# A change to a kernel

A Trainium2 kernel in Tile. Each change is traced through the code before it is run; then its result is given, and at the end why.

## The inputs

From the reference program:

~~~python
D_MODEL = 1024
BATCH = 1
SEQ = 256
DEPTH = 1
D_MIX = D_MODEL
ATT_HEADS = 8
HEAD_DIM = 64
D_ATT = ATT_HEADS * HEAD_DIM
D_CONV = D_MIX - D_ATT
DILATED_PATTERNS = ((128, 1), (512, 4), (2048, 16))
ROPE_THETA = 500000.0
ROT_DIM = HEAD_DIM // 4
CONV_WIDTH = 31
N_MEM = 256
XATT_HEADS = 4
XATT_HEAD_DIM = D_MODEL // XATT_HEADS
D_FF = 4 * D_MODEL
D_IN = 3 * D_ATT + 2 * D_CONV
EPS = 1e-6
NEG_INF = -1e30
DEPTH_2 = 2
D_MIX_2 = D_MODEL
DN_HEADS = 6
DN_WIDTH = DN_HEADS * HEAD_DIM
FX_HEADS = 6
FX_WIDTH = FX_HEADS * HEAD_DIM
POOL_GROUPS = 4
POOL_WIDTH = D_MIX_2 - DN_WIDTH - FX_WIDTH
POOL_GROUP_DIM = POOL_WIDTH // POOL_GROUPS
POOL_WINDOWS = (2, 4, 8, 16)
CONV_WIDTH_2 = 4
DN_CHUNK = 64
FX_BLOCK = 128
D_FF_2 = 2816
N_EXPERTS = 8
TOP_K = 2
D_FF_EXPERT = 1536
N_DENSE = (DEPTH_2 + 1) // 2
N_MOE = DEPTH_2 // 2
N_IN = 4 * DN_WIDTH + 2 * DN_HEADS + 3 * FX_WIDTH + FX_HEADS + POOL_WIDTH
F32 = jnp.float32
_drawn_inputs = setup_inputs
def setup_inputs(seed=0):
    out = dict(first_inputs(seed))
    for name, value in second_inputs(seed + 1).items():
        if name != "x":
            out[name + "_2"] = value
    return out
def setup_inputs(seed=0):
    import zlib
    import numpy as np
    out = dict(_drawn_inputs(seed))
    spreads = {}
    factors = {'norm_mix_g': 3.899,
     'conv_ln_g': 3.298,
     'conv_ln_b': 3.757,
     'norm_x_g': 8.0,
     'norm_mem_g': 8.0,
     'dn_onorm_2': 2.81,
     'fx_qnorm_2': 4.902,
     'fx_knorm_2': 7.517,
     'norm_mlp_g': 3.104}
    for name, (base, spread) in spreads.items():
        noise = np.random.default_rng([zlib.crc32(name.encode()), seed]).standard_normal(out[name].shape)
        drawn = base * np.exp(spread * noise) if base else spread * noise
        out[name] = __import__('jax').numpy.asarray(drawn.astype(out[name].dtype))
    for name, factor in factors.items():
        out[name] = (out[name] * factor).astype(out[name].dtype)
    return out
~~~

## The kernel

This version passes the check below. Parts that the changes do not touch are left out, as marked.

~~~python
import math
import numpy as np
import concourse.bass as bass
import concourse.tile as tile
from concourse import mybir
F32 = mybir.dt.float32
F32R = mybir.dt.float32r
I32 = mybir.dt.int32
AF = mybir.ActivationFunctionType
ALU = mybir.AluOpType
AX = mybir.AxisListType
PSUM = bass.MemoryType.PSUM
P = 128
T = 256
D = 1024
KD = D // P
NH1 = 8
HD = 64
NF1 = 32
XH = 4
NH2 = 6
NP2 = NH2 // 2
DF2 = 2816
NF2 = DF2 // P
NE = 8
DFE = 1536
NFE = DFE // P
CW = 31
EPS = 1e-6
BIG = 1e30
BLK = 8
def _sections():
    secs = []
    def stat(sec, name, idx, nts, nk, korder=None):
        secs.append((sec, [(name, idx, k, [(c * P, P)]) for c in nts for k in (korder or range(nk))]))
    def mov(sec, name, idx, c0, n, width, nk):
        secs.append((sec, [(name, idx, k, [(c0 + j * width, width)]) for j in range(n) for k in range(nk)]))
# ... lines 38 to 53 left out
        for n, cnt in (("dk", 3), ("fq", 3), ("fk", 3), ("dq", 3), ("dv", 3), ("dz", 3)):
# ... lines 55 to 68 left out
    blocks, where, total = [], {}, 0
# ... lines 70 to 82 left out
        where[sec] = lst
# ... lines 84 to 95 left out
        dst = flat[o:o + wd * P].reshape(P, wd)
        c = 0
        for name, idx, k, segs in b:
# ... lines 99 to 104 left out
def _fm(v):
    return np.ascontiguousarray(v.reshape(-1, P).T)
def _bc(v):
    return np.broadcast_to(v.reshape(1, -1), (P, v.size))
def _param_cols():
    cols = [("mixg", 8), ("xg", 8), ("memg", 8), ("mlpg", 8), ("fing", 8),
            ("cb", 4), ("clg", 4), ("clb", 4), ("cw", 4 * CW)]
    for l in range(2):
        cols += [(f"n1{l}", 8), (f"n2{l}", 8), (f"dc{l}", 36), (f"on{l}", 1), (f"fq{l}", 1), (f"fk{l}", 1),
                 (f"ps{l}", 2), (f"pw{l}", 128), (f"dt{l}", 6), (f"al{l}", 6), (f"fb{l}", 6)]
    cols += [("rt", 64), ("n2b", D)]
    off, o = {}, 0
    for n, w in cols:
        off[n] = (o, w)
        o += w
    return off, o
# ... lines 121 to 123 left out
    def put(name, v):
        o, w = off[name]
        a[:, o:o + w] = v
# ... lines 127 to 148 left out
    put("n2b", _bc(inp["norm2_2"][1]))
    return a
NC1 = 1536
NBR = 18 + 768
def _const_cols():
    cols = [("qc", 256), ("qs", 256), ("kc", 256), ("ks", 256), ("lm", 512), ("id", 128), ("tri", 256), ("dm", 128),
            ("tu", 128), ("su", 128), ("io", 256), ("md", 128), ("mt", 128), ("eye", 256), ("rc", 512), ("lt", 64)]
    cols += [("br", 18 + 768)]
    off, o = {}, 0
    for n, w in cols:
        off[n] = (o, w)
        o += w
    return off, o
def _consts():
    off, n = _const_cols()
    a = np.zeros((P, n), np.float32)
    def put(name, v):
        o, w = off[name]
        a[:, o:o + w] = v
# ... lines 168 to 174 left out
    c[:half], c[half:2 * half] = cos, cos
    s[:half], s[half:2 * half] = -sin, sin
    c, s = np.concatenate([c, c]), np.concatenate([s, s])
    put("qc", c * HD ** -0.5)
    put("qs", s * HD ** -0.5)
    put("kc", c)
    put("ks", s)
    i = np.arange(T)[:, None]
    j = np.arange(T)[None, :]
    d = np.abs(i - j)
    cnt = np.zeros((T, T))
    for window, dil in ((128, 1), (512, 4), (2048, 16)):
        cnt += (d % dil == 0) & (d // dil <= window // (2 * dil))
    lm = np.where(cnt > 0, np.log(np.maximum(cnt, 1)), -BIG)
    put("lm", lm.reshape(2, P, T).transpose(1, 0, 2).reshape(P, 2 * T))
    r = np.arange(P)[:, None]
    q = np.arange(P)[None, :]
# ... lines 192 to 198 left out
    put("mt", (r // 32 == q // 32) & (r // 16 < q // 16))
    put("eye", np.broadcast_to(np.eye(16).reshape(1, 256), (P, 256)))
    one = np.zeros((P, 18))
    sel = np.zeros((P, 6, P))
    for part in (0, 32):
        one[part:part + 18] = np.eye(18)
        for cc in range(3):
            for jj in range(2):
                sel[part + 2 * cc + jj, cc, 64 * jj:64 * jj + 64] = 1
                sel[part + 6 + 2 * cc + jj, 3 + cc, 64 * jj:64 * jj + 64] = 1
    put("br", np.concatenate([one, sel.reshape(P, 768)], 1))
    rc = np.zeros((P, 2, T))
    for g, w in enumerate((2, 4, 8, 16)):
        rc[64 * (g % 2):64 * (g % 2) + 64, g // 2] = 1.0 / np.minimum(np.arange(1, T + 1), w)
# ... lines 213 to 216 left out
class _Stream:
    def __init__(self, nc, dram, raws, hi, lo, piece=1024):
        _, self.where, self.info, _ = _plan()
        self.nc, self.dram, self.raws, self.pools, self.piece = nc, dram, raws, (hi, lo), piece
        self.n, self.tiles, self.tag = 0, {}, ""
    def load(self, b):
# ... lines 223 to 226 left out
        raw = ring.tile([P, BLK * P], F32, tag="raw", name=f"raw{self.tag}{b}")
        hi = self.pools[0].tile([P, BLK * P], F32R, tag="whi", name=f"whi{self.tag}{b}")
        lo = self.pools[1].tile([P, BLK * P], F32R, tag="wlo", name=f"wlo{self.tag}{b}")
# ... lines 230 to 234 left out
        self.tiles[b] = (hi, lo)
    def take(self, sec):
        for b, o, w in self.where[sec]:
            if b not in self.tiles:
                self.load(b)
            hi, lo = self.tiles[b]
            yield hi[:, o:o + w], lo[:, o:o + w]
def emit(tc, xT, memT, wts, params, consts, out, tap=None):
    nc = tc.nc
    from contextlib import ExitStack
    es = ExitStack()
    def pool(name, bufs=1, space=None, st=None):
        kw = {} if space is None else {"space": space}
        return (st or es).enter_context(tc.tile_pool(name=name, bufs=bufs, **kw))
    cp = pool("cp")
# ... lines 250 to 253 left out
    psD = pool("psD", 3, PSUM)
    psF = pool("psF", 2, PSUM)
    uid = [0]
    def nm(s):
        uid[0] += 1
        return f"{s}_{uid[0]}"
    def tl(p, shape, tag, dt=F32, bufs=None):
        kw = {} if bufs is None else {"bufs": bufs}
        return p.tile(shape, dt, tag=tag, name=nm(tag), **kw)
    def bank(which=None):
        return tl(which or psD, [P, 512], "bank")
    V, S, G, PE = nc.vector, nc.scalar, nc.gpsimd, nc.tensor
    def mm(o, l, r, start=True, stop=True, **kw):
        PE.matmul(o, l, r, start=start, stop=stop, **kw)
    sets = {"E": "exp_and_others", "L": "natural_log_exp_and_others", "S": "silu_and_others"}
# ... lines 269 to 271 left out
    def act_set(new):
        if acts["set"] == new:
            return
        pre = S.preload_act_table_set(sets[new]).ins
        for name in acts["used"]:
            tc.add_manual_dep(pre, name, order, reason="table set")
        acts.update(set=new, pre=pre, used=[])
    def actv(o, i, func, **kw):
        need = serves.get(func)
        if need and (acts["set"] or "-") not in need:
            act_set(need[-1])
        ins = S.activation(o, i, func, **kw).ins
        if need and not acts.get("off"):
            tc.add_manual_dep(ins, acts["pre"].name, order, reason="table set")
            acts["used"].append(ins.name)
    def tt(o, a, b, op, eng=None):
        (eng or V).tensor_tensor(out=o, in0=a, in1=b, op=op)
    def stt(o, a, s, b, op0, op1):
        V.scalar_tensor_tensor(out=o, in0=a, scalar=s, in1=b, op0=op0, op1=op1)
    def ttr(o, a, b, op0, op1, init, acc):
        V.tensor_tensor_reduce(out=o, in0=a, in1=b, op0=op0, op1=op1, scale=1.0, scalar=init, accum_out=acc)
    poff, pn = _param_cols()
    coff, cn = _const_cols()
    pn -= D
    pm = cp.tile([P, pn], F32, name="pm")
    cn -= NBR
    cs = cp.tile([P, cn - NC1], F32, name="cs")
    br = cp.tile([64, NBR], F32R, name="br")
    cs1 = [None]
    def pr(name, a=0, n=None):
        o, w = poff[name]
        return pm[:, o + a:o + (w if n is None else a + n)]
    def cst(name, a=0, n=None):
        o, w = coff[name]
        buf = cs1[0] if o < NC1 else cs
        o -= 0 if o < NC1 else NC1
        return buf[:, o + a:o + (w if n is None else a + n)]
    W = _Stream(nc, wts, [wraw], whi, wlo)
# ... lines 310 to 319 left out
    ones = cp.tile([P, P], F32, name="ones")
    G.memset(ones, 1.0)
    bones = cp.tile([P, P], F32, name="bones")
# ... lines 323 to 325 left out
    pz = [cp.tile([P, 4, P], F32, name=f"pz{c}") for c in range(3)]
    for t in pz:
        G.memset(t, 0.0)
    eps = cp.tile([P, 1], F32, name="eps")
    G.memset(eps, EPS)
    ln8 = cp.tile([P, 1], F32, name="ln8")
    G.memset(ln8, -math.log(8.0))
    ident = cst("id")
    def split(src, hi, lo):
        S.copy(hi, src)
        tt(lo, src, hi.bitcast(F32), ALU.subtract)
    def rsqrt_from(ps, scale, n, tag="rs", bias=None, bufs=3):
        w = tl(sm, [P, n], "lnt" if n == T else "lns")
        actv(w, ps, AF.Ln, bias=eps, scale=scale)
        r = tl(sm, [P, n], tag, bufs=bufs)
        actv(r, w, AF.Exp, bias=0.0 if bias is None else bias, scale=-0.5)
        return r
    def to_cols(r):
        ps = bank(psF)
        for t in range(2):
            PE.transpose(ps[:, t * P:(t + 1) * P], r[:, t * P:(t + 1) * P], ident)
        c = tl(sm, [P, 2], "rcol", bufs=2)
        V.tensor_copy(c, ps[:, 0:T:P])
        return c
    class Norm:
        def __init__(self, g, pe=False):
            self.g, self.pe = g, bank(psF) if pe else None
            self.hi, self.lo, self.acc = [None] * KD, [None] * KD, None
        def chunk(self, c, src, extra=None):
# ... lines 355 to 367 left out
            else:
                a = tl(sm, [P, T], "sqa", bufs=2)
                tt(a, self.acc, sq, ALU.add)
                self.acc = a
        def finish(self, cols=False):
            ps = self.pe
            if ps is None:
                ps = bank(psF)
                mm(ps[:, :T], ones, self.acc)
            self.rstd = rsqrt_from(ps[:, :T], 1.0 / D, T, "rstd", bufs=2)
        def cols(self):
            self.rcol = to_cols(self.rstd)
        def col(self, t):
            return self.rcol[:, t:t + 1]
    def dense_s(sec, hi, lo, nk, evac, nts, hook=None, it=None):
        it = it or W.take(sec)
        for nt in nts:
            ps = bank(psA)[:, :T]
            for k in range(nk):
                wh, wl = next(it)
                mm(ps, wh, hi[k], k == 0, False)
                mm(ps, wh, lo[k], False, False)
                mm(ps, wl, hi[k], False, k == nk - 1)
            evac(nt, ps)
            if hook:
                hook()
        return it
    def dense_m(sec, hi, lo, nk, width, evac, n, hook=None):
# ... lines 396 to 409 left out
    def mids(p, n):
        return ([tl(p, [P, T], f"mhi{c}", F32R) for c in range(n)],
                [tl(p, [P, T], f"mlo{c}", F32R) for c in range(n)])
# ... lines 413 to 415 left out
    with ExitStack() as st:
        at = pool("b1", 1, st=st)
        cs1[0] = at.tile([P, NC1], F32, name="cs1")
# ... lines 419 to 427 left out
        def ev_ag(nt, ps):
            c = nt // 2
            if nt % 2 == 0:
                a = tl(at, [P, T], "ahalf", bufs=2)
                stt(a, ps, 0.5, n1.rstd, ALU.mult, ALU.mult)
                ahalf[c] = a
            else:
                g = tl(at, [P, T], "gate", bufs=2)
                tt(g, ps, n1.rstd, ALU.mult)
                th = tl(at, [P, T], "gth", bufs=2)
                actv(th, g, AF.Tanh, scale=0.5)
                stt(upad[c][:, 15:15 + T], th, 1.0, ahalf[c], ALU.add, ALU.mult)
        dense_s("ag", n1.hi, n1.lo, KD, ev_ag, range(8))
        nc.sync.dma_start(out=cs1[0], in_=consts[:, :NC1])
        nc.sync.dma_start(out=cs, in_=consts[:, NC1:cn])
        brf = at.tile([64, NBR], F32, name="brf")
        nc.sync.dma_start(out=brf, in_=consts[:64, cn:])
        G.tensor_copy(br, brf)
        act_set("L")
        cacc = [tl(at, [P, T], f"cacc{c}") for c in range(4)]
        def conv_steps():
            for c in range(4):
                a = cacc[c]
                for i in range(CW):
                    wcol = pr("cw", c * CW + i, 1)
                    src = upad[c][:, i:i + T]
                    if i == 0:
                        S.activation(a, src, AF.Identity, bias=pr("cb", c, 1), scale=wcol)
                    else:
                        stt(a, src, wcol, a, ALU.mult, ALU.add)
                    yield
        conv = conv_steps()
        def conv_hook(n=5):
            for _ in range(n):
                if next(conv, "end") == "end":
                    return
        n1.cols()
        vtok = [tl(at, [P, 512], f"vtok{t}") for t in range(2)]
        def ev_v(j, t, ps):
            S.activation(vtok[t], ps, AF.Copy, scale=n1.col(t))
# ... lines 468 to 485 left out
        def att_pair(c):
            po = bank(psF)
            pts = []
            for j in range(2):
# ... lines 490 to 493 left out
                p = tl(at, [P, 2, T], "prob", bufs=3)
                mx = tl(at, [P, 4], "mx", bufs=4)
                for q in range(2):
                    ttr(p[:, q, :], ps[:, q * T:(q + 1) * T], cst("lm", q * T, T), ALU.add, ALU.max, -BIG, mx[:, q:q + 1])
                V.tensor_scalar_mul(mx[:, 0:2], mx[:, 0:2], -1.0)
                for q in range(2):
                    actv(p[:, q, :], p[:, q, :], AF.Exp, bias=mx[:, q:q + 1], accum_out=mx[:, 2 + q:3 + q])
                V.reciprocal(mx[:, 2:4], mx[:, 2:4])
                for q in range(2):
                    S.activation(p[:, q, :], p[:, q, :], AF.Copy, scale=mx[:, 2 + q:3 + q])
                pt_ps = bank()
                for kt_ in range(2):
# ... lines 506 to 529 left out
        def ev_xk(nt, ps):
            tt(xk[nt], ps, nmem.rstd, ALU.mult)
        def ev_xv(j, t, ps):
            S.activation(xv[t][:, j * 512:(j + 1) * 512], ps, AF.Copy, scale=nmem.col(t))
# ... lines 534 to 536 left out
        ps = bank()
# ... lines 538 to 546 left out
        ps = bank()
# ... lines 548 to 561 left out
    def residual_dense(sec, hi, lo, nk, norm):
        def ev(nt, ps):
            tt(h[nt], ps, h[nt], ALU.add)
            if norm is not None:
                norm.chunk(nt, h[nt])
        dense_s(sec, hi, lo, nk, ev, range(8))
# ... lines 568 to 574 left out
        at = pool("b1x", 1, st=st)
        xq = [tl(at, [P, T], f"xq{c}") for c in range(8)]
        mhi, mlo = mids(at, 8)
        def ev_xq(nt, ps):
            tt(xq[nt], ps, nx.rstd, ALU.mult)
        itq = W.take("xq")
        for hd in range(XH):
# ... lines 582 to 615 left out
    gg = cp.tile([P, 8], F32, name="gg")
    tt(gg, pr("fing"), pr("n10"), ALU.mult)
    with ExitStack() as st:
        at = pool("b1m", 1, st=st)
# ... lines 620 to 623 left out
        def ev_up(nt, ps):
            r = tl(at, [P, T], "relu", bufs=2)
            S.activation(r, ps, AF.Relu)
            v = tl(at, [P, T], "relu2", bufs=2)
            tt(v, r, r, ALU.mult)
            split(v, uhi[nt], ulo[nt])
# ... lines 630 to 648 left out
    ps = bank()
# ... lines 650 to 653 left out
    rx = rsqrt_from(fr2, 1.0 / D, T)
    rfin = nfin.rstd
    rin = tl(sm, [P, T], "rin", bufs=1)
    tt(rin, rx, rfin, ALU.mult)
    for c in range(KD):
        stt(h[c], h[c], pr("fing", c, 1), rfin, ALU.mult, ALU.mult)
    if tap and tap("x1", h):
        return es.close()
    nrm = nfin
    nrm.rstd = rin
    nrm.cols()
    def mixer(l, norm2):
        s = str(l)
        hi, lo, rstd = nrm.hi, nrm.lo, nrm.rstd
        with ExitStack() as st:
            dn = pool("dn" + s, 1, st=st)
            dr = pool("dr" + s, 1, bass.MemoryType.DRAM, st=st)
            dd = dr.tile([12, P * 129], F32, name="dd" + s)
            dz = dr.tile([96, 256], F32, name="dz" + s)
            mhi, mlo = [None] * 8, [None] * 8
            def mid(c, th, tlo):
                mhi[c] = tl(dn, [P, T], th, F32R)
                mlo[c] = tl(dn, [P, T], tlo, F32R)
                return mhi[c], mlo[c]
            def t2(tag, shape=None, dt=F32, bufs=1):
                return tl(dn, shape or [P, T], tag, dt, bufs)
            abf = t2("cva", bufs=2)
            def ev_abf(nt, ps):
                tt(abf, ps, rstd, ALU.mult)
# ... lines 683 to 688 left out
            ncv = [0]
            def conv_silu(ci, ps, dst):
                y = ypads[ncv[0] % 2]
                ncv[0] += 1
                tt(y[:, 3:], ps, rstd, ALU.mult)
                a = t2("cva", bufs=2)
                S.activation(a, y[:, 0:T], AF.Copy, scale=cwh[:, 4 * ci:4 * ci + 1])
                for i in range(1, 4):
                    stt(a, y[:, i:i + T], cwh[:, 4 * ci + i:4 * ci + i + 1], a, ALU.mult, ALU.add)
                th = t2("cvt", bufs=2)
                actv(th, a, AF.Tanh)
                stt(dst, v3(th), 1.0, v3(a), ALU.add, ALU.mult)
            v3 = lambda a: a.rearrange("p (n t) -> p n t", n=2)
            def rn_of(src, scale, psp, tag, bias=None):
                sq = t2(tag, bufs=2)
                S.activation(sq if len(src.shape) == 2 else v3(sq), src, AF.Square)
                ps = bank(psp)
                mm(ps[:, :T], bones, sq)
                return rsqrt_from(ps[:, :T], scale, T, "rs", bias)
# ... lines 708 to 716 left out
            def b3(ap, n=6):
                return ap.unsqueeze(1).to_broadcast([P, 2, n])
            xa = t2("ga0", [P, 2, 12])
            rt = t2("rt", [P, 2, 18])
            rhl = t2("rhl", [P, 2, 64])
            G.memset(rhl, 0.0)
            tt(xa[:, :, 0:6], pt[:, :, 0:6], b3(pr("dt" + s)), ALU.add)
            stt(xa[:, :, 6:12], pt[:, :, 64:70], -1.0, b3(pr("fb" + s)), ALU.mult, ALU.subtract)
            eb = t2("geb", [P, 2, 6])
            actv(eb, pt[:, :, 32:38], AF.Exp, scale=-1.0)
# ... lines 727 to 753 left out
            kdf = t2("kdf", [P, 6])
            tt(kdf, ps[:, 24:30], rt[:, 0, 6:12], ALU.subtract)
            actv(kdf, kdf, AF.Exp)
            rhi = rhl[:, :, 0:18]
            S.copy(rhi.bitcast(F32R), rt)
            tt(rhl[:, :, 32:50].bitcast(F32R), rt, rhi, ALU.subtract)
            ps = bank()
            for t in range(2):
                PE.transpose(ps[:64, t * P:(t + 1) * P], rhl[:, t, :], ident)
            rows = t2("rows", [64, T], F32R)
            V.tensor_copy(rows, ps[:64, :T])
            def spread(o, i):
                mm(o, br[:, i:i + 1].to_broadcast([64, P]), rows)
            for c in range(3):
                rn = rn_of(kT[c], 1.0, psD, "l2s")
                tt(kT[c], kT[c], rn, ALU.mult)
                ps = bank()
                mm(ps[:, :T], br[:, 18 + c * P:18 + (c + 1) * P], rows)
                tt(kbq[c][:, :, 0, :], v3(kT[c]), v3(ps[:, :T]), ALU.mult)
            b4 = lambda a, n=4: a.unsqueeze(1).to_broadcast([P, n, P])
            g4 = lambda a: a.rearrange("p (n i) -> p n i", n=4)
            fl = lambda a: a.rearrange("p n i -> p (n i)")
            qk = [t2(f"qk{c}", [P, 4, P]) for c in range(3)]
            Xs, Xts, As = [], [], []
            sub = t2("pws", [96, 16, 16], bufs=2)
            def products(dst, c, a, dec):
                for j in range(2):
                    hs = slice(64 * j, 64 * j + 64)
                    ps = bank()
                    for n in range(2):
                        mm(ps[:, n * P:(n + 1) * P], kT[c][hs, n * P:(n + 1) * P], kbq[c][hs, n, a, :])
                    tt(dst[:, 2 * j:2 * j + 2], v3(ps[:, :T]), dec[:, 2 * j:2 * j + 2], ALU.mult)
            for c in range(3):
                psg = bank()
# ... lines 788 to 798 left out
                for i in range(4):
                    PE.transpose(ps[:, i * P:(i + 1) * P], At[:, i, :], ident)
                A = t2(f"A{c}", [P, 4, P])
                S.copy(A, g4(ps))
                nc.scalar.dma_start(out=bass.AP(dd.tensor, dd.offset + 4 * c * P * 129, [[P, P], [P * 129, 4], [1, P]]), in_=At)
                nc.scalar.dma_start(out=sub[32 * c:32 * c + 32],
                                    in_=bass.AP(dd.tensor, dd.offset + 4 * c * P * 129, [[16 * 129, 32], [P, 16], [1, 16]]))
                As.append(A)
            z = t2("cva", [96, 16, 16], bufs=2)
            V.tensor_copy(z, cst("eye")[:96].rearrange("p (c r) -> p c r", c=16))
            w = t2("pws", [96, 16, 16], bufs=2)
            for r in range(1, 16):
                stt(w[:, :r, :r], z[:, :r, :r], -1.0, sub[:, :r, r].unsqueeze(1).to_broadcast([96, r, r]), ALU.mult, ALU.mult)
                V.tensor_reduce(out=z[:, :r, r:r + 1], in_=w[:, :r, :r], axis=AX.X, op=ALU.add)
            nc.scalar.dma_start(out=dz, in_=z.rearrange("p c r -> p (c r)"))
            zc = t2("cvt", [P, 12, 16], bufs=2)
            nc.scalar.dma_start(out=zc, in_=bass.AP(dz.tensor, dz.offset, [[16, P], [2048, 12], [1, 16]]))
            for c in range(3):
                X = t2(f"X{c}", [P, 4, P])
                Xt = t2(f"Xt{c}", [P, 4, P])
# ... lines 819 to 852 left out
            for c in range(3):
# ... lines 854 to 860 left out
                for i in range(4):
                    mm(ps[:64, i * HD:(i + 1) * HD], X[:64, i, :64], p64[:64, i, :])
                S.activation(Xt[:64, :, 64:], ps[:64, :T].rearrange("p (n i) -> p n i", n=4), AF.Copy, scale=-1.0)
            qn = [t2(f"fqn{c}") for c in range(3)]
            kn = [t2(f"fkn{c}") for c in range(3)]
            def ev_f(dst, g, bias):
                def ev(nt, ps):
                    tt(dst[nt], ps, rstd, ALU.mult)
                    rn = rn_of(dst[nt], 1.0 / HD, psF, "l2s", bias)
                    stt(dst[nt], dst[nt], pr(g + s), rn, ALU.mult, ALU.mult)
                return ev
            dense_s("fq" + s, hi, lo, KD, ev_f(qn, "fq", ln8), range(3))
            dense_s("fk" + s, hi, lo, KD, ev_f(kn, "fk", None), range(3))
            act_set("E")
            dense_s("dq" + s, hi, lo, KD, lambda nt, ps: conv_silu(nt, ps, kbq[nt][:, :, 1, :]), range(3))
            vT = [t2(f"vT{c}") for c in range(3)]
            dense_s("dv" + s, hi, lo, KD, lambda nt, ps: conv_silu(6 + nt, ps, v3(vT[nt])), range(3))
            zs = [t2(f"z{c}") for c in range(3)]
            def ev_z(nt, ps):
                z = zs[nt]
                stt(z, ps, 0.5, rstd, ALU.mult, ALU.mult)
                th = t2("cvt", bufs=2)
                actv(th, z, AF.Tanh)
                stt(z, th, 1.0, z, ALU.add, ALU.mult)
            dense_s("dz" + s, hi, lo, KD, ev_z, range(3))
            fv = [t2(f"fv{t}", [P, 384]) for t in range(2)]
            def ev_fv(j, t, ps):
                S.activation(fv[t], ps, AF.Copy, scale=nrm.col(t))
            dense_m("fv" + s, hi, lo, KD, 384, ev_fv, 1)
            act_set("L")
            for c in range(3):
                q = kbq[c][:, :, 1, :]
                rn = rn_of(q, 1.0, psD, "l2s")
                stt(q, q, 0.125, v3(rn), ALU.mult, ALU.mult)
                products(qk[c], c, 1, qk[c])
            for c in range(3):
                psc = bank(psF)
                for j in range(2):
                    spread(psc[:, j * T:(j + 1) * T], 12 + 2 * c + j)
                cms = []
                for j in range(2):
                    hd = 2 * c + j
                    cm = t2("cm", [P, 384], bufs=2)
                    stt(cm[:, 0:P], psc[:, j * T:j * T + P], rt[:, 0, 12 + hd:13 + hd], cst("tri", P, P), ALU.subtract, ALU.add)
                    stt(cm[:, P:], psc[:, j * T:(j + 1) * T], rt[:, 1, 12 + hd:13 + hd], cst("tri"), ALU.subtract, ALU.add)
                    cms.append(cm)
                pts = []
                for j in range(2):
                    hd, hs = 2 * c + j, slice(64 * j, 64 * j + 64)
                    ps = bank(psF)
                    mm(ps[:, 0:P], qn[c][hs, 0:P], kn[c][hs, 0:P])
                    mm(ps[:, P:P + T], qn[c][hs, P:T], kn[c][hs, :])
                    cm = cms[j]
                    p = t2("fp", [P, 384], bufs=2)
                    mx = t2("fmx", [P, 4], bufs=4)
                    segs = (slice(0, P), slice(P, P + T))
                    for q in range(2):
                        ttr(p[:, segs[q]], ps[:, segs[q]], cm[:, segs[q]], ALU.subtract, ALU.max, -BIG, mx[:, q:q + 1])
                    V.tensor_scalar_mul(mx[:, 0:2], mx[:, 0:2], -1.0)
                    for q in range(2):
                        actv(p[:, segs[q]], p[:, segs[q]], AF.Exp, bias=mx[:, q:q + 1], accum_out=mx[:, 2 + q:3 + q])
                    V.reciprocal(mx[:, 2:4], mx[:, 2:4])
                    for q in range(2):
                        V.tensor_scalar_mul(p[:, segs[q]], p[:, segs[q]], mx[:, 2 + q:3 + q])
                    pt_ps = bank(psF)
                    for i in range(3):
                        PE.transpose(pt_ps[:, i * P:(i + 1) * P], p[:, i * P:(i + 1) * P], ident)
                    pt_ = t2("fpt", [P, 384], bufs=2)
                    S.copy(pt_, pt_ps[:, :384])
                    pts.append(pt_)
                po = bank(psF)
                for j in range(2):
                    hs = slice(64 * j, 64 * j + 64)
                    vs = slice(c * P + 64 * j, c * P + 64 * j + 64)
                    mm(po[hs, 0:T], fv[0][:, vs], pts[j][:, 0:T], True, False)
                    mm(po[hs, P:T], fv[1][:, vs], pts[j][:, T:384], False, True)
                split(po[:, :T], *mid(3 + c, f"fqn{c}", f"fkn{c}"))
            vb = [t2(f"vb{n}", [P, 6, HD]) for n in range(2)]
            b64 = lambda a: a.unsqueeze(2).to_broadcast([P, 6, HD])
            h6 = lambda a: a[:, :384].rearrange("p (h d) -> p h d", h=6)
            for n in range(2):
                ps = bank()
                for c in range(3):
                    PE.transpose(ps[:, c * P:(c + 1) * P], vT[c][:, n * P:(n + 1) * P], ident)
                tt(vb[n], h6(ps), b64(rt[:, n, 0:6]), ALU.mult)
            ps = bank()
            for c in range(3):
                PE.transpose(ps[:, c * P:(c + 1) * P], kT[c][:, 0:P], ident)
            kd = t2("kd", [P, 6, HD])
            tt(kd, h6(ps), b64(kdf), ALU.mult)
            ps = bank()
            for c in range(3):
                mm(ps[:, c * P:(c + 1) * P], br[:, 18 + (3 + c) * P:18 + (4 + c) * P], rows[:, P:])
            eg = t2("eg", [P, 3, P])
            actv(eg, ps[:, :384].rearrange("p (c i) -> p c i", c=3), AF.Exp)
            kbe = t2("X1", [P, 3, P])
            qd = t2("X2", [P, 3, P])
# ... lines 958 to 983 left out
            for c in range(3):
                ps = bank()
                for j in range(2):
                    hd, hs = 2 * c + j, slice(64 * j, 64 * j + 64)
                    mm(ps[hs, :P], vn0[:, hd, :], qk[c][:, 2 * j, :])
                    mm(ps[hs, P:T], vn1[:, hd, :], qk[c][:, 2 * j + 1, :], True, False)
                    mm(ps[hs, P:T], st_[hs, c, :], qd[hs, c, :], False, True)
                S.copy(ot[c], ps[:, :T])
            def ev_pl(nt, ps):
                x = t2("px", [P, T + 16], bufs=2)
                G.memset(x[:, 0:16], 0.0)
                tt(x[:, 16:], ps, rstd, ALU.mult)
                ws = t2("pws", bufs=2)
                a = x
                for lvl in range(4):
                    d = 1 << lvl
                    b = t2(f"pa{lvl % 2}", [P, T + 16])
                    G.memset(b[:, 0:16], 0.0)
                    tt(b[:, 16:], a[:, 16:], a[:, 16 - d:16 - d + T], ALU.add)
                    a = b
                    if lvl // 2 == nt:
                        g = slice(64 * (lvl % 2), 64 * (lvl % 2) + 64)
                        tt(ws[g], a[g, 16:], cst("rc", nt * T, T)[g], ALU.mult)
                    if lvl == 2 * nt + 1:
                        break
                tt(ws, ws, x[:, 16:], ALU.subtract)
                ps = bank(psF)
                for j in range(2):
                    hs = slice(64 * j, 64 * j + 64)
                    mm(ps[hs, :T], pr("pw" + s, nt * HD, HD)[hs], ws[hs])
                y = t2("pws", bufs=2)
                V.tensor_scalar_mul(y, ps[:, :T], pr("ps" + s, nt, 1))
                split(y, *mid(6 + nt, f"mh{nt}", f"ml{nt}"))
            dense_s("pl" + s, hi, lo, KD, ev_pl, range(2))
            for c in range(3):
                rn = rn_of(ot[c], 1.0 / HD, psD, "l2s")
                stt(ot[c], ot[c], pr("on" + s), rn, ALU.mult, ALU.mult)
                tt(ot[c], ot[c], zs[c], ALU.mult)
                split(ot[c], *mid(c, f"kT{c}", f"kbq{c}"))
            if l:
                norm2.n2b = [t2("w4", [P, 512], bufs=4) for _ in range(2)]
                for i in range(2):
                    nc.sync.dma_start(out=norm2.n2b[i], in_=params[:, pn + 512 * i:pn + 512 * (i + 1)])
            residual_dense("wo" + s, mhi, mlo, KD, norm2)
    nrm2 = Norm(lambda c: pr("n20", c, 1))
    mixer(0, nrm2)
    nrm = nrm2
    nrm.finish()
    if tap and tap("x2", h):
        return es.close()
    with ExitStack() as st:
        at = pool("ff", 1, st=st)
# ... lines 1036 to 1038 left out
        def ev_gu(nt, ps):
            c = nt // 2
            if nt % 2 == 0:
                g = tl(at, [P, T], "fg", bufs=2)
                tt(g, ps, nrm.rstd, ALU.mult)
                actv(g, g, AF.Silu)
                tt(g, g, nrm.rstd, ALU.mult, G)
                gs[c] = g
            else:
                u = tl(at, [P, T], "fu", bufs=2)
                tt(u, ps, gs[c], ALU.mult)
                split(u, uhi[c], ulo[c])
# ... lines 1051 to 1060 left out
        def __init__(self):
            self.lg, self.acc = None, None
# ... lines 1063 to 1092 left out
    def t3(tag, shape, dt=F32, bufs=1):
        return tl(mo, shape, tag, dt, bufs)
# ... lines 1095 to 1100 left out
    ps = bank(psF)
# ... lines 1102 to 1116 left out
    V.tensor_reduce(out=rank, in_=cmpa, axis=AX.X, op=ALU.add)
    selr = t3("sel", [P, 2, NE], F32R)
    V.tensor_single_scalar(selr, rank, 1.5, op=ALU.is_lt)
    sel = selr.bitcast(F32)
    ps = bank(psF)
# ... lines 1122 to 1129 left out
    V.tensor_reduce(out=cmax, in_=ps[:, 2 * NE:3 * NE], axis=AX.X, op=ALU.max)
# ... lines 1131 to 1141 left out
    V.tensor_reduce(out=rm[:, 0:2], in_=lgt, axis=AX.X, op=ALU.max)
# ... lines 1143 to 1145 left out
    V.tensor_reduce(out=rm[:, 2:4], in_=lgt, axis=AX.X, op=ALU.add)
# ... lines 1147 to 1150 left out
    V.tensor_reduce(out=rm[:, 0:2], in_=gate, axis=AX.X, op=ALU.add)
# ... lines 1152 to 1154 left out
    def t3(tag, shape, dt=F32, bufs=1):
        return tl(mo2, shape, tag, dt, bufs)
    W.raws = [wraw, pool("mraw", 3)]
    def experts(s0, tg):
        W.tiles, W.tag = {}, tg
# ... lines 1160 to 1229 left out
def _arrays(inputs):
    inp = {k: np.asarray(v) for k, v in inputs.items()}
    fmx = lambda a: np.ascontiguousarray(a[0].T.reshape(KD, P, T).transpose(1, 0, 2).reshape(P, KD * T))
    return {"in_x_dram": fmx(inp["x"]), "in_mem_dram": fmx(inp["mem"]), "in_w_dram": _pack_weights(inp),
            "in_p_dram": _pack_params(inp), "in_c_dram": _consts()}
def kernel(**inputs):
    import concourse.bacc as bacc
    from concourse.bass_utils import run_bass_kernel_spmd
    arrays = _arrays(inputs)
    nc = bacc.Bacc("TRN2", target_bir_lowering=False, num_devices=1)
    args = [nc.dram_tensor(n, a.shape, mybir.dt.from_np(a.dtype), kind="ExternalInput").ap() for n, a in arrays.items()]
    o = nc.dram_tensor("out_0_dram", (T, D), F32, kind="ExternalOutput").ap()
    with tile.TileContext(nc) as tc:
        emit(tc, *args, o)
    r = run_bass_kernel_spmd(nc, [arrays], core_ids=[0])
    return r.results[0]["out_0_dram"].reshape(1, T, D)
~~~

## The check

Each version is built for the chip and then run in the instruction-level simulator with its race detector on. The run must end, and the outputs must be finite and agree with the reference within bounds. A version can fail by a data race, a semaphore race, a deadlock, NaN or inf, wrong values, a read of memory that it has not written, or a refusal by the build. The simulator fills memory that was never written with NaN and refuses most reads of bytes that still belong to an earlier tile. Tile gives a tile its slot at its first write; tiles of one tag take their slots in the order in which the code first writes them, while other ready work may be reordered; a deadlock over slots is found when the kernel is built.

## Change 1, to the kernel above

~~~diff
--- before.py
+++ after.py
@@ -149,11 +149,11 @@
     put("n2b", _bc(inp["norm2_2"][1]))
     return a
 NC1 = 1536
-NBR = 18 + 768
+NBR = 18 + 768 + 18
 def _const_cols():
     cols = [("qc", 256), ("qs", 256), ("kc", 256), ("ks", 256), ("lm", 512), ("id", 128), ("tri", 256), ("dm", 128),
             ("tu", 128), ("su", 128), ("io", 256), ("md", 128), ("mt", 128), ("eye", 256), ("rc", 512), ("lt", 64)]
-    cols += [("br", 18 + 768)]
+    cols += [("br", NBR)]
     off, o = {}, 0
     for n, w in cols:
         off[n] = (o, w)
@@ -175,8 +175,8 @@
     c[:half], c[half:2 * half] = cos, cos
     s[:half], s[half:2 * half] = -sin, sin
     c, s = np.concatenate([c, c]), np.concatenate([s, s])
-    put("qc", c * HD ** -0.5)
-    put("qs", s * HD ** -0.5)
+    put("qc", -c * HD ** -0.5)
+    put("qs", -s * HD ** -0.5)
     put("kc", c)
     put("ks", s)
     i = np.arange(T)[:, None]
@@ -185,7 +185,7 @@
     cnt = np.zeros((T, T))
     for window, dil in ((128, 1), (512, 4), (2048, 16)):
         cnt += (d % dil == 0) & (d // dil <= window // (2 * dil))
-    lm = np.where(cnt > 0, np.log(np.maximum(cnt, 1)), -BIG)
+    lm = np.where(cnt > 0, -np.log(np.maximum(cnt, 1)), BIG)
     put("lm", lm.reshape(2, P, T).transpose(1, 0, 2).reshape(P, 2 * T))
     r = np.arange(P)[:, None]
     q = np.arange(P)[None, :]
@@ -200,13 +200,13 @@
     put("eye", np.broadcast_to(np.eye(16).reshape(1, 256), (P, 256)))
     one = np.zeros((P, 18))
     sel = np.zeros((P, 6, P))
-    for part in (0, 32):
+    for part in (0, 32, 64, 96):
         one[part:part + 18] = np.eye(18)
         for cc in range(3):
             for jj in range(2):
                 sel[part + 2 * cc + jj, cc, 64 * jj:64 * jj + 64] = 1
                 sel[part + 6 + 2 * cc + jj, 3 + cc, 64 * jj:64 * jj + 64] = 1
-    put("br", np.concatenate([one, sel.reshape(P, 768)], 1))
+    put("br", np.concatenate([one, sel.reshape(P, 768), -one], 1))
     rc = np.zeros((P, 2, T))
     for g, w in enumerate((2, 4, 8, 16)):
         rc[64 * (g % 2):64 * (g % 2) + 64, g // 2] = 1.0 / np.minimum(np.arange(1, T + 1), w)
@@ -296,7 +296,7 @@
     pm = cp.tile([P, pn], F32, name="pm")
     cn -= NBR
     cs = cp.tile([P, cn - NC1], F32, name="cs")
-    br = cp.tile([64, NBR], F32R, name="br")
+    br = cp.tile([P, NBR], F32R, name="br")
     cs1 = [None]
     def pr(name, a=0, n=None):
         o, w = poff[name]
@@ -440,8 +440,8 @@
         dense_s("ag", n1.hi, n1.lo, KD, ev_ag, range(8))
         nc.sync.dma_start(out=cs1[0], in_=consts[:, :NC1])
         nc.sync.dma_start(out=cs, in_=consts[:, NC1:cn])
-        brf = at.tile([64, NBR], F32, name="brf")
-        nc.sync.dma_start(out=brf, in_=consts[:64, cn:])
+        brf = at.tile([P, NBR], F32, name="brf")
+        nc.sync.dma_start(out=brf, in_=consts[:, cn:])
         G.tensor_copy(br, brf)
         act_set("L")
         cacc = [tl(at, [P, T], f"cacc{c}") for c in range(4)]
@@ -494,10 +494,9 @@
                 p = tl(at, [P, 2, T], "prob", bufs=3)
                 mx = tl(at, [P, 4], "mx", bufs=4)
                 for q in range(2):
-                    ttr(p[:, q, :], ps[:, q * T:(q + 1) * T], cst("lm", q * T, T), ALU.add, ALU.max, -BIG, mx[:, q:q + 1])
-                V.tensor_scalar_mul(mx[:, 0:2], mx[:, 0:2], -1.0)
+                    ttr(p[:, q, :], ps[:, q * T:(q + 1) * T], cst("lm", q * T, T), ALU.add, ALU.min, BIG, mx[:, q:q + 1])
                 for q in range(2):
-                    actv(p[:, q, :], p[:, q, :], AF.Exp, bias=mx[:, q:q + 1], accum_out=mx[:, 2 + q:3 + q])
+                    actv(p[:, q, :], p[:, q, :], AF.Exp, bias=mx[:, q:q + 1], scale=-1.0, accum_out=mx[:, 2 + q:3 + q])
                 V.reciprocal(mx[:, 2:4], mx[:, 2:4])
                 for q in range(2):
                     S.activation(p[:, q, :], p[:, q, :], AF.Copy, scale=mx[:, 2 + q:3 + q])
@@ -655,14 +654,13 @@
     rfin = nfin.rstd
     rin = tl(sm, [P, T], "rin", bufs=1)
     tt(rin, rx, rfin, ALU.mult)
-    for c in range(KD):
-        stt(h[c], h[c], pr("fing", c, 1), rfin, ALU.mult, ALU.mult)
-    if tap and tap("x1", h):
-        return es.close()
+    def scale_h():
+        for c in range(KD):
+            stt(h[c], h[c], pr("fing", c, 1), rfin, ALU.mult, ALU.mult)
     nrm = nfin
     nrm.rstd = rin
     nrm.cols()
-    def mixer(l, norm2):
+    def mixer(l, norm2, before_out=None):
         s = str(l)
         hi, lo, rstd = nrm.hi, nrm.lo, nrm.rstd
         with ExitStack() as st:
@@ -718,7 +716,7 @@
                 return ap.unsqueeze(1).to_broadcast([P, 2, n])
             xa = t2("ga0", [P, 2, 12])
             rt = t2("rt", [P, 2, 18])
-            rhl = t2("rhl", [P, 2, 64])
+            rhl = t2("rhl", [P, 2, 2, 64])
             G.memset(rhl, 0.0)
             tt(xa[:, :, 0:6], pt[:, :, 0:6], b3(pr("dt" + s)), ALU.add)
             stt(xa[:, :, 6:12], pt[:, :, 64:70], -1.0, b3(pr("fb" + s)), ALU.mult, ALU.subtract)
@@ -754,21 +752,21 @@
             kdf = t2("kdf", [P, 6])
             tt(kdf, ps[:, 24:30], rt[:, 0, 6:12], ALU.subtract)
             actv(kdf, kdf, AF.Exp)
-            rhi = rhl[:, :, 0:18]
-            S.copy(rhi.bitcast(F32R), rt)
-            tt(rhl[:, :, 32:50].bitcast(F32R), rt, rhi, ALU.subtract)
+            rhi, rt2 = rhl[:, :, :, 0:18], rt.unsqueeze(2).to_broadcast([P, 2, 2, 18])
+            S.copy(rhi.bitcast(F32R), rt2)
+            tt(rhl[:, :, :, 32:50].bitcast(F32R), rt2, rhi, ALU.subtract)
             ps = bank()
             for t in range(2):
-                PE.transpose(ps[:64, t * P:(t + 1) * P], rhl[:, t, :], ident)
-            rows = t2("rows", [64, T], F32R)
-            V.tensor_copy(rows, ps[:64, :T])
+                PE.transpose(ps[:, t * P:(t + 1) * P], rhl[:, t].rearrange("p a b -> p (a b)"), ident)
+            rows = t2("rows", [P, T], F32R)
+            V.tensor_copy(rows, ps[:, :T])
             def spread(o, i):
-                mm(o, br[:, i:i + 1].to_broadcast([64, P]), rows)
+                mm(o, br[:64, i:i + 1].to_broadcast([64, P]), rows[:64])
             for c in range(3):
                 rn = rn_of(kT[c], 1.0, psD, "l2s")
                 tt(kT[c], kT[c], rn, ALU.mult)
                 ps = bank()
-                mm(ps[:, :T], br[:, 18 + c * P:18 + (c + 1) * P], rows)
+                mm(ps[:, :T], br[:64, 18 + c * P:18 + (c + 1) * P], rows[:64])
                 tt(kbq[c][:, :, 0, :], v3(kT[c]), v3(ps[:, :T]), ALU.mult)
             b4 = lambda a, n=4: a.unsqueeze(1).to_broadcast([P, n, P])
             g4 = lambda a: a.rearrange("p (n i) -> p n i", n=4)
@@ -776,10 +774,10 @@
             qk = [t2(f"qk{c}", [P, 4, P]) for c in range(3)]
             Xs, Xts, As = [], [], []
             sub = t2("pws", [96, 16, 16], bufs=2)
-            def products(dst, c, a, dec):
+            def products(dst, c, a, dec, psp=psD):
                 for j in range(2):
                     hs = slice(64 * j, 64 * j + 64)
-                    ps = bank()
+                    ps = bank(psp)
                     for n in range(2):
                         mm(ps[:, n * P:(n + 1) * P], kT[c][hs, n * P:(n + 1) * P], kbq[c][hs, n, a, :])
                     tt(dst[:, 2 * j:2 * j + 2], v3(ps[:, :T]), dec[:, 2 * j:2 * j + 2], ALU.mult)
@@ -800,19 +798,19 @@
                     PE.transpose(ps[:, i * P:(i + 1) * P], At[:, i, :], ident)
                 A = t2(f"A{c}", [P, 4, P])
                 S.copy(A, g4(ps))
-                nc.scalar.dma_start(out=bass.AP(dd.tensor, dd.offset + 4 * c * P * 129, [[P, P], [P * 129, 4], [1, P]]), in_=At)
-                nc.scalar.dma_start(out=sub[32 * c:32 * c + 32],
+                nc.sync.dma_start(out=bass.AP(dd.tensor, dd.offset + 4 * c * P * 129, [[P, P], [P * 129, 4], [1, P]]), in_=At)
+                nc.sync.dma_start(out=sub[32 * c:32 * c + 32],
                                     in_=bass.AP(dd.tensor, dd.offset + 4 * c * P * 129, [[16 * 129, 32], [P, 16], [1, 16]]))
                 As.append(A)
-            z = t2("cva", [96, 16, 16], bufs=2)
+            z = t2("z16", [96, 16, 16])
             V.tensor_copy(z, cst("eye")[:96].rearrange("p (c r) -> p c r", c=16))
             w = t2("pws", [96, 16, 16], bufs=2)
             for r in range(1, 16):
                 stt(w[:, :r, :r], z[:, :r, :r], -1.0, sub[:, :r, r].unsqueeze(1).to_broadcast([96, r, r]), ALU.mult, ALU.mult)
                 V.tensor_reduce(out=z[:, :r, r:r + 1], in_=w[:, :r, :r], axis=AX.X, op=ALU.add)
-            nc.scalar.dma_start(out=dz, in_=z.rearrange("p c r -> p (c r)"))
-            zc = t2("cvt", [P, 12, 16], bufs=2)
-            nc.scalar.dma_start(out=zc, in_=bass.AP(dz.tensor, dz.offset, [[16, P], [2048, 12], [1, 16]]))
+            nc.sync.dma_start(out=dz, in_=z.rearrange("p c r -> p (c r)"))
+            zc = t2("zc", [P, 12, 16])
+            nc.sync.dma_start(out=zc, in_=bass.AP(dz.tensor, dz.offset, [[16, P], [2048, 12], [1, 16]]))
             for c in range(3):
                 X = t2(f"X{c}", [P, 4, P])
                 Xt = t2(f"Xt{c}", [P, 4, P])
@@ -863,14 +861,14 @@
                 S.activation(Xt[:64, :, 64:], ps[:64, :T].rearrange("p (n i) -> p n i", n=4), AF.Copy, scale=-1.0)
             qn = [t2(f"fqn{c}") for c in range(3)]
             kn = [t2(f"fkn{c}") for c in range(3)]
-            def ev_f(dst, g, bias):
+            def ev_f(dst, g, bias, sign):
                 def ev(nt, ps):
-                    tt(dst[nt], ps, rstd, ALU.mult)
+                    stt(dst[nt], ps, sign, rstd, ALU.mult, ALU.mult)
                     rn = rn_of(dst[nt], 1.0 / HD, psF, "l2s", bias)
                     stt(dst[nt], dst[nt], pr(g + s), rn, ALU.mult, ALU.mult)
                 return ev
-            dense_s("fq" + s, hi, lo, KD, ev_f(qn, "fq", ln8), range(3))
-            dense_s("fk" + s, hi, lo, KD, ev_f(kn, "fk", None), range(3))
+            dense_s("fq" + s, hi, lo, KD, ev_f(qn, "fq", ln8, -1.0), range(3))
+            dense_s("fk" + s, hi, lo, KD, ev_f(kn, "fk", None, 1.0), range(3))
             act_set("E")
             dense_s("dq" + s, hi, lo, KD, lambda nt, ps: conv_silu(nt, ps, kbq[nt][:, :, 1, :]), range(3))
             vT = [t2(f"vT{c}") for c in range(3)]
@@ -890,67 +888,25 @@
             act_set("L")
             for c in range(3):
                 q = kbq[c][:, :, 1, :]
-                rn = rn_of(q, 1.0, psD, "l2s")
+                rn = rn_of(q, 1.0, psF, "l2s")
                 stt(q, q, 0.125, v3(rn), ALU.mult, ALU.mult)
-                products(qk[c], c, 1, qk[c])
-            for c in range(3):
-                psc = bank(psF)
-                for j in range(2):
-                    spread(psc[:, j * T:(j + 1) * T], 12 + 2 * c + j)
-                cms = []
-                for j in range(2):
-                    hd = 2 * c + j
-                    cm = t2("cm", [P, 384], bufs=2)
-                    stt(cm[:, 0:P], psc[:, j * T:j * T + P], rt[:, 0, 12 + hd:13 + hd], cst("tri", P, P), ALU.subtract, ALU.add)
-                    stt(cm[:, P:], psc[:, j * T:(j + 1) * T], rt[:, 1, 12 + hd:13 + hd], cst("tri"), ALU.subtract, ALU.add)
-                    cms.append(cm)
-                pts = []
-                for j in range(2):
-                    hd, hs = 2 * c + j, slice(64 * j, 64 * j + 64)
-                    ps = bank(psF)
-                    mm(ps[:, 0:P], qn[c][hs, 0:P], kn[c][hs, 0:P])
-                    mm(ps[:, P:P + T], qn[c][hs, P:T], kn[c][hs, :])
-                    cm = cms[j]
-                    p = t2("fp", [P, 384], bufs=2)
-                    mx = t2("fmx", [P, 4], bufs=4)
-                    segs = (slice(0, P), slice(P, P + T))
-                    for q in range(2):
-                        ttr(p[:, segs[q]], ps[:, segs[q]], cm[:, segs[q]], ALU.subtract, ALU.max, -BIG, mx[:, q:q + 1])
-                    V.tensor_scalar_mul(mx[:, 0:2], mx[:, 0:2], -1.0)
-                    for q in range(2):
-                        actv(p[:, segs[q]], p[:, segs[q]], AF.Exp, bias=mx[:, q:q + 1], accum_out=mx[:, 2 + q:3 + q])
-                    V.reciprocal(mx[:, 2:4], mx[:, 2:4])
-                    for q in range(2):
-                        V.tensor_scalar_mul(p[:, segs[q]], p[:, segs[q]], mx[:, 2 + q:3 + q])
-                    pt_ps = bank(psF)
-                    for i in range(3):
-                        PE.transpose(pt_ps[:, i * P:(i + 1) * P], p[:, i * P:(i + 1) * P], ident)
-                    pt_ = t2("fpt", [P, 384], bufs=2)
-                    S.copy(pt_, pt_ps[:, :384])
-                    pts.append(pt_)
-                po = bank(psF)
-                for j in range(2):
-                    hs = slice(64 * j, 64 * j + 64)
-                    vs = slice(c * P + 64 * j, c * P + 64 * j + 64)
-                    mm(po[hs, 0:T], fv[0][:, vs], pts[j][:, 0:T], True, False)
-                    mm(po[hs, P:T], fv[1][:, vs], pts[j][:, T:384], False, True)
-                split(po[:, :T], *mid(3 + c, f"fqn{c}", f"fkn{c}"))
+                products(qk[c], c, 1, qk[c], psF)
             vb = [t2(f"vb{n}", [P, 6, HD]) for n in range(2)]
             b64 = lambda a: a.unsqueeze(2).to_broadcast([P, 6, HD])
             h6 = lambda a: a[:, :384].rearrange("p (h d) -> p h d", h=6)
             for n in range(2):
-                ps = bank()
+                ps = bank(psF)
                 for c in range(3):
                     PE.transpose(ps[:, c * P:(c + 1) * P], vT[c][:, n * P:(n + 1) * P], ident)
                 tt(vb[n], h6(ps), b64(rt[:, n, 0:6]), ALU.mult)
-            ps = bank()
+            ps = bank(psF)
             for c in range(3):
                 PE.transpose(ps[:, c * P:(c + 1) * P], kT[c][:, 0:P], ident)
             kd = t2("kd", [P, 6, HD])
             tt(kd, h6(ps), b64(kdf), ALU.mult)
-            ps = bank()
+            ps = bank(psF)
             for c in range(3):
-                mm(ps[:, c * P:(c + 1) * P], br[:, 18 + (3 + c) * P:18 + (4 + c) * P], rows[:, P:])
+                mm(ps[:, c * P:(c + 1) * P], br[:64, 18 + (3 + c) * P:18 + (4 + c) * P], rows[:64, P:])
             eg = t2("eg", [P, 3, P])
             actv(eg, ps[:, :384].rearrange("p (c i) -> p c i", c=3), AF.Exp)
             kbe = t2("X1", [P, 3, P])
@@ -989,6 +945,48 @@
                     mm(ps[hs, P:T], vn1[:, hd, :], qk[c][:, 2 * j + 1, :], True, False)
                     mm(ps[hs, P:T], st_[hs, c, :], qd[hs, c, :], False, True)
                 S.copy(ot[c], ps[:, :T])
+            segs = (slice(0, P), slice(P, P + T))
+            fps, fpts = {}, {}
+            def fx_scores(hd):
+                c, hs = hd // 2, slice(64 * (hd % 2), 64 * (hd % 2) + 64)
+                one, neg = br[hs, 12 + hd:13 + hd], br[hs, 798 + hd:799 + hd]
+                ps = bank(psF)
+                for q, sg in enumerate(segs):
+                    n = (q + 1) * P
+                    mm(ps[:, sg], qn[c][hs, q * P:n], kn[c][hs, :n], True, False)
+                    mm(ps[:, sg], rows[hs, q * P:n], neg.to_broadcast([64, n]), False, False)
+                    mm(ps[:, sg], one.to_broadcast([64, P]), rows[hs, :n], False, True)
+                p = t2("fp", [P, 384], bufs=3)
+                mx = t2("fmx", [P, 4], bufs=4)
+                for q, sg in enumerate(segs):
+                    ttr(p[:, sg], ps[:, sg], cst("tri", P - q * P, P + q * P), ALU.add, ALU.min, BIG, mx[:, q:q + 1])
+                for q, sg in enumerate(segs):
+                    actv(p[:, sg], p[:, sg], AF.Exp, bias=mx[:, q:q + 1], scale=-1.0, accum_out=mx[:, 2 + q:3 + q])
+                V.reciprocal(mx[:, 2:4], mx[:, 2:4])
+                V.tensor_scalar_mul(p[:, segs[0]], p[:, segs[0]], mx[:, 2:3])
+                S.activation(p[:, segs[1]], p[:, segs[1]], AF.Copy, scale=mx[:, 3:4])
+                fps[hd] = p
+            def fx_turn(hd):
+                ps = bank(psF)
+                for i in range(3):
+                    PE.transpose(ps[:, i * P:(i + 1) * P], fps[hd][:, i * P:(i + 1) * P], ident)
+                fpts[hd] = t2("fpt", [P, 384], bufs=3)
+                S.copy(fpts[hd], ps[:, :384])
+            def fx_out(c):
+                po = bank(psF)
+                for j in range(2):
+                    hs = slice(64 * j, 64 * j + 64)
+                    vs = slice(c * P + 64 * j, c * P + 64 * j + 64)
+                    mm(po[hs, 0:T], fv[0][:, vs], fpts[2 * c + j][:, 0:T], True, False)
+                    mm(po[hs, P:T], fv[1][:, vs], fpts[2 * c + j][:, T:384], False, True)
+                split(po[:, :T], *mid(3 + c, f"fqn{c}", f"fkn{c}"))
+            fx_scores(0)
+            for hd in range(6):
+                if hd < 5:
+                    fx_scores(hd + 1)
+                fx_turn(hd)
+                if hd % 2:
+                    fx_out(hd // 2)
             def ev_pl(nt, ps):
                 x = t2("px", [P, T + 16], bufs=2)
                 G.memset(x[:, 0:16], 0.0)
@@ -1020,13 +1018,15 @@
                 stt(ot[c], ot[c], pr("on" + s), rn, ALU.mult, ALU.mult)
                 tt(ot[c], ot[c], zs[c], ALU.mult)
                 split(ot[c], *mid(c, f"kT{c}", f"kbq{c}"))
+            if before_out:
+                before_out()
             if l:
                 norm2.n2b = [t2("w4", [P, 512], bufs=4) for _ in range(2)]
                 for i in range(2):
                     nc.sync.dma_start(out=norm2.n2b[i], in_=params[:, pn + 512 * i:pn + 512 * (i + 1)])
             residual_dense("wo" + s, mhi, mlo, KD, norm2)
     nrm2 = Norm(lambda c: pr("n20", c, 1))
-    mixer(0, nrm2)
+    mixer(0, nrm2, scale_h)
     nrm = nrm2
     nrm.finish()
     if tap and tap("x2", h):
~~~

### Trace

1. Diff in order.
- `NBR` 786 → 804; the `br` constants gain `-one` and copies at partitions 64 and 96.
- `qc`, `qs` and `lm` change sign.
- `br` and `brf` go from 64 to 128 partitions, with their DMA.
- `att_pair`: min with `BIG`, `scale=-1.0`, negation removed.
- `h` scaling becomes `scale_h`, called before `wo0`; the `x1` tap goes.
- `rhl` [P,2,2,64], `rows` [P,T]; `spread` and two matmuls take `[:64]`.
- `products` takes a pool. The dd/dz DMAs move to sync. New tags `z16`, `zc`.
- `ev_f` takes a sign.
- The fx block moves after the `ot` copies as `fx_scores`, `fx_turn`, `fx_out`; `cm` goes, `fp` and `fpt` get 3 slots; several banks move to `psF`.
- `before_out` is called before `residual_dense`.

2. Constant widths. The parts are 18 + 768 + 18 = 804 = `NBR`, and `_const_cols` uses the same name, so `put` fits. `cn -= NBR` leaves `cs` the same width, and `consts[:, cn:]` is [128,804], equal to `brf`. The last replica ends at row 96+18 = 114 < 128. Columns: `-one` starts at 786, and head hd wants unit row 12+hd, so column 798+hd; for hd=5 that is 803, the last one. Indices agree.

3. Do all 128 partitions of `rows` hold data before they are read? `G.memset(rhl, 0.0)` covers 2·2·64 columns. `rhi` writes columns 0:18 of both copies, the subtract writes 32:50 of both. The transpose for t takes `rhl[:, t]` flattened to [P,128], output `ps[:, t*P:(t+1)*P]`, so partition 64a+b holds column b of copy a. `V.tensor_copy(rows, ps[:, :T])` then fills [128,256]. Gaps at 18–31 and 50–63 are zeros, not NaN, so zero weights there are harmless. Partitions 64:128 repeat 0:64, matching the replicas in `br`.

4. Operand shapes of the split: `rt.unsqueeze(2).to_broadcast([P,2,2,18])` has steps 18, 0, 1; the output steps are 128, 64, 1. These are three free dims. The Trainium skill's page on Vector scalar operands and state mentions three 3-D patterns for the tensor_tensor layout, and three dims fit. The lo part reads `rhi` as plain bytes after the F32R copy, a same-tile dependency that Tile orders.

5. Sign in the first attention. Negating both `qc` and `qs` negates the rotated, scaled query, if `ev_qk` (partly left out) uses them linearly. Then x = −qk − log cnt, masked +1e30. `ALU.min` from `BIG` gives m = min x, and exp(−x + m) equals exp(score − max). A masked entry gives exp(−1e30 + m) = 0. The diagonal has count 3, so m is finite. The removed multiply had only produced −max, which m now is; the ACT read still depends on the `ttr` accumulator.

6. Fx algebra. Before: cm = F_k − F_q + tri, score = qk − cm, so `tri` is positive where masked. Now `qn` carries −1 from `stt(dst[nt], ps, sign, rstd, ...)`; squaring in `rn_of` is unaffected. The three matmuls add −qk, then lhsT `rows[hs, qP:n]` against `neg` giving −F_q on each output partition, then `one` against `rows[hs, :n]` giving +F_k. Adding `tri` gives −score. Equal.

7. Shapes by segment. q=0: n=128, lhsT [64,128], rhs [64,128], output 0:128, tri offset 128 width 128. q=1: n=256, lhsT columns 128:256, rhs [64,256], output 128:384, tri offset 0 width 256. Both match the removed lines. hd=3 gives c=1, hs=64:128; hd=5 gives c=2. All operands of one matmul start at the same partition.

8. Does the second segment's `start=True` damage the first? The PSUM page of the Trainium skill says such a matmul clears bits over the whole 2 KiB bank, not data. Segment 0 has already had all three matmuls when segment 1 starts, and within a segment only the first clears. Sums survive. All matmuls of one head use one row half, and each head takes its own bank; matmuls within it are the same row tile. `br` and `rows` are written as F32R by copies, so the F32R operands are rounded by a producer. The zero-step moving operand `neg.to_broadcast` has no printed precedent as a moving operand; a zero step appears in the printed stationary form. The skill pages describe patterns as step/count pairs, which can encode step 0, yet builder acceptance stays residual.

9. Slots. `fp` with 3: p0, p1, turn0, p2, turn1, p3; p3 takes p0's slot after turn0, which is earlier in code. p5 takes p2's slot after turn2, also earlier. `fpt` with 3: 0, 1, out0, 2, 3 (slot of 0, released by out0), out1, 4, 5, out2. `fmx` with 4: the fifth follows head 0's multiplies. `psF` with 2: each score bank is read by its `ttr`s, each turn bank by a copy, each `po` by `split`; no bank is held across a later first write that needs it.

10. Could `mid(3+c, "fqn..", "fkn..")` block on `qn[c]`? The order is scores 2c+1, then scores 2c+2, then out c. The last reads of `qn[c]` and `kn[c]` are in scores 2c+1, before the new tiles' first writes. Scores 2c+2 read `qn[c+1]`. No cycle. The final `mid(c, "kT", "kbq")` stays after all uses.

11. Longer lives. `fv`, `qn`, `kn`, `rows` now last past lines 958–983, which are left out; a tag reuse of `fv0` or `fv1` there could block, but nothing printed shows one. The printed tiles between use `vb`, `kd`, `eg`, `X1`, `X2`, none of these.

12. `scale_h`. It reads `rfin`, tag `rstd`, 2 slots. The next printed `rstd` write is `nrm2.finish()`, after mixer 0. Norm statistics inside the mixer use `rs`. Printed reads of `h` before `wo0`: none, since the mixer uses stored `hi`, `lo` and `rstd`. The call comes before `tt(h[nt], ps, h[nt], ALU.add)`, so `h` is scaled once. `tap` is None in the check.

13. DMA move. The write of `dd` and the read with its diagonal pattern are on one queue, and the DMA page says a shared queue does not order landing. The dependence between them goes through the Tile DRAM tile and a completion wait, attached regardless of queue. `z16` and `zc` are separately written before read: `z` by the eye copy, `zc` by DMA. Sync also may carry weights (`load` is partly left out); added waits on it point to earlier work.

14. Space: `rhl` +512 B, `z16` +1024, `zc` +768, `fp`/`fpt` +3072, `cm` −3072, `br` +72: about 2.4 KiB per partition. The total cannot be formed.

15. Weighing. No certain fault emerged. The riskiest new access is the 64:128 half of `rows` and `br`, closed by the memset, the double copy and the full transpose for `rows`, and by the replicas and the 128-partition DMA for `br`. Residual risks are a hidden tag reuse across 958–983, space, and the zero-step moving operand. The forecast is that the check passes.

Verdict before the run: it passes the check (chance of passing: 80 in 100).

### Result

The version passed the check.

## Why change 1 passed

A near version failed with a data race:

~~~text
PsumBankConflict: PSUM bank conflict (core 0): PE WRITE(bank_800_6516) and the earlier PE WRITE(bank_800_6516) both use PSUM bank 6, partitions 0-31, and nothing orders them: the earlier instruction is PE instruction #3686 and engine PE is only synchronized with PE instructions through #3675. PSUM collision: two Tensor Engine matmuls from different row tiles (stationary operands at SBUF partitions 64 and 0, tiling mode 64x128) write the same PSUM bank quadrant (partitions 0-127 and 0-127) without ordering. The PE array runs different row tiles of one tiling mode concurrently; on trn2 this is NRT error 1004 (PSUM_COLLISION) at 4 or more fp32 columns per matmul and silently wrong sums at 1-2 c [cut]
~~~

From that version to this one (the hunks that bear on the fault; one other is left out):

~~~diff
--- before.py
+++ after.py
@@ -201,5 +201,5 @@
     one = np.zeros((P, 18))
     sel = np.zeros((P, 6, P))
-    for part in (0, 32):
+    for part in (0, 32, 64, 96):
         one[part:part + 18] = np.eye(18)
         for cc in range(3):
@@ -297,5 +297,5 @@
     cn -= NBR
     cs = cp.tile([P, cn - NC1], F32, name="cs")
-    br = cp.tile([64, NBR], F32R, name="br")
+    br = cp.tile([P, NBR], F32R, name="br")
     cs1 = [None]
     def pr(name, a=0, n=None):
@@ -441,6 +441,6 @@
         nc.sync.dma_start(out=cs1[0], in_=consts[:, :NC1])
         nc.sync.dma_start(out=cs, in_=consts[:, NC1:cn])
-        brf = at.tile([64, NBR], F32, name="brf")
-        nc.sync.dma_start(out=brf, in_=consts[:64, cn:])
+        brf = at.tile([P, NBR], F32, name="brf")
+        nc.sync.dma_start(out=brf, in_=consts[:, cn:])
         G.tensor_copy(br, brf)
         act_set("L")
@@ -717,5 +717,5 @@
             xa = t2("ga0", [P, 2, 12])
             rt = t2("rt", [P, 2, 18])
-            rhl = t2("rhl", [P, 2, 64])
+            rhl = t2("rhl", [P, 2, 2, 64])
             G.memset(rhl, 0.0)
             tt(xa[:, :, 0:6], pt[:, :, 0:6], b3(pr("dt" + s)), ALU.add)
@@ -753,19 +753,19 @@
             tt(kdf, ps[:, 24:30], rt[:, 0, 6:12], ALU.subtract)
             actv(kdf, kdf, AF.Exp)
-            rhi = rhl[:, :, 0:18]
-            S.copy(rhi.bitcast(F32R), rt)
-            tt(rhl[:, :, 32:50].bitcast(F32R), rt, rhi, ALU.subtract)
+            rhi, rt2 = rhl[:, :, :, 0:18], rt.unsqueeze(2).to_broadcast([P, 2, 2, 18])
+            S.copy(rhi.bitcast(F32R), rt2)
+            tt(rhl[:, :, :, 32:50].bitcast(F32R), rt2, rhi, ALU.subtract)
             ps = bank()
             for t in range(2):
-                PE.transpose(ps[:64, t * P:(t + 1) * P], rhl[:, t, :], ident)
-            rows = t2("rows", [64, T], F32R)
-            V.tensor_copy(rows, ps[:64, :T])
+                PE.transpose(ps[:, t * P:(t + 1) * P], rhl[:, t].rearrange("p a b -> p (a b)"), ident)
+            rows = t2("rows", [P, T], F32R)
+            V.tensor_copy(rows, ps[:, :T])
             def spread(o, i):
-                mm(o, br[:, i:i + 1].to_broadcast([64, P]), rows)
+                mm(o, br[:64, i:i + 1].to_broadcast([64, P]), rows[:64])
             for c in range(3):
                 rn = rn_of(kT[c], 1.0, psD, "l2s")
                 tt(kT[c], kT[c], rn, ALU.mult)
                 ps = bank()
-                mm(ps[:, :T], br[:, 18 + c * P:18 + (c + 1) * P], rows)
+                mm(ps[:, :T], br[:64, 18 + c * P:18 + (c + 1) * P], rows[:64])
                 tt(kbq[c][:, :, 0, :], v3(kT[c]), v3(ps[:, :T]), ALU.mult)
             b4 = lambda a, n=4: a.unsqueeze(1).to_broadcast([P, n, P])
@@ -950,11 +950,11 @@
             def fx_scores(hd):
                 c, hs = hd // 2, slice(64 * (hd % 2), 64 * (hd % 2) + 64)
-                one, neg = br[:, 12 + hd:13 + hd], br[:, 798 + hd:799 + hd]
+                one, neg = br[hs, 12 + hd:13 + hd], br[hs, 798 + hd:799 + hd]
                 ps = bank(psF)
                 for q, sg in enumerate(segs):
                     n = (q + 1) * P
                     mm(ps[:, sg], qn[c][hs, q * P:n], kn[c][hs, :n], True, False)
-                    mm(ps[:, sg], rows[:, q * P:n], neg.to_broadcast([64, n]), False, False)
-                    mm(ps[:, sg], one.to_broadcast([64, P]), rows[:, :n], False, True)
+                    mm(ps[:, sg], rows[hs, q * P:n], neg.to_broadcast([64, n]), False, False)
+                    mm(ps[:, sg], one.to_broadcast([64, P]), rows[hs, :n], False, True)
                 p = t2("fp", [P, 384], bufs=3)
                 mx = t2("fmx", [P, 4], bufs=4)
~~~

The place most likely to break was the accumulation group in `fx_scores`. For odd `hd`, `hs` is 64:128, so `qn[c][hs, ...]` and `kn[c][hs, ...]` start at partition 64. In the near version the next two matmuls of the same group took `rows[:, q * P:n]` and `br[:, 12 + hd:13 + hd]` from 64-partition tiles, which start at partition 0. Two row tiles then wrote one bank with only TensorE queue order between them. The message says this: stationary operands "at SBUF partitions 64 and 0, tiling mode 64x128", same bank, unordered. It does not name the source lines; the pair is likely the `qn`/`kn` matmul and a `rows` or `one` matmul of an odd head.

The passing version keeps all six matmuls of a head on one row tile through `one, neg = br[hs, 12 + hd:13 + hd], br[hs, 798 + hd:799 + hd]` and `rows[hs, ...]`. That needs real data at 64:128. The `rhl` double copy with the 128-row transpose fills `rows`, and `for part in (0, 32, 64, 96)` with the 128-partition DMA fills `br`.

The rule comes from the message and from the Trainium skill's PSUM page: two TensorE writes from different row tiles of one tiling mode into one bank and quadrant collide, and software must order them.

On a chip. No chip run of this version is shown, and a pass in the simulator leaves that open.

The trace in hindsight. The forecast was right. Step 8 decided it: "All matmuls of one head use one row half, and each head takes its own bank; matmuls within it are the same row tile." Step 7 added equal start partitions, and steps 2 and 3 showed that the upper halves hold data. Step 15 ranked that half as a missing-data risk and did not name the collision it prevents.

One small slip was found, in step 14: its listed terms sum to 2376 bytes, which is about 2.3 KiB and not 2.4, and it leaves out the 72 bytes that `brf` gains in the `b1` pool. Neither bears on the outcome. Recounted: 18+768+18 = 804; last `neg` column 803; space 512+1024+768+3072−3072+72 = 2376 bytes.

Steps 5, 11, 12 and 13 leaned partly on left-out lines. The pass settles, for this check, the build of the zero-step moving operand, the space, and the reuse doubt of step 11.

To carry over. When a matmul with a new operand joins an accumulation group whose other operands are sliced at partition 64, and it has the same tiling mode, check that every operand of the group starts at the same partition or that a wait or an explicit drain orders the matmuls, and that the tiles feeding it hold real data there.
